# Gated sigmoid kernel: splitting of the second tile's load and the last tile's store, and where odd tiles wait for their output slot

A Trainium2 kernel in Tile, reviewed for correctness before it was run.

## The reference

~~~python
import numpy as np
def setup_inputs():
    return {
        "x": np.random.randn(8192, 8192).astype(np.float32),
    }
def reference(x: np.ndarray) -> np.ndarray:
    a, b = np.split(x, 2, axis=-1)
    return a * (1 / (1 + np.exp(-b)))
import numpy as _np_drawn
_drawn = setup_inputs
def setup_inputs():
    _np_drawn.random.seed(32211537)
    return _drawn()
~~~

## The kernel before

This version passed the check below.

~~~python
from contextlib import ExitStack
import concourse.bass as bass
import concourse.tile as tile
from concourse import mybir
from concourse._compat import with_exitstack
def _tiles(ctx, tc, x, out):
    nc = tc.nc
    P = nc.NUM_PARTITIONS
    fp32 = mybir.dt.float32
    SIG = mybir.ActivationFunctionType.Sigmoid
    n_rows, n_cols = x.shape
    half = n_cols // 2
    R = 2
    SLOTS = 2
    n_tiles = n_rows // (P * R)
    x_t = x.rearrange("(n p r) m -> n p (r m)", p=P, r=R)
    out_t = out.rearrange("(n p r) m -> n p (r m)", p=P, r=R)
    pool = ctx.enter_context(tc.tile_pool(name="io", bufs=1))
    xs = [pool.tile([P, R * n_cols], fp32, name=f"x_sb{k}") for k in range(SLOTS)]
    os = [pool.tile([P, R * half], fp32, name=f"o_sb{k}") for k in range(SLOTS)]
    whole = [(0, 8)]
    rows = [(0, 4), (4, 8)]
    fourths = [(0, 2), (2, 4), (4, 6), (6, 8)]
    loads = [whole] * n_tiles
    works = [whole] * n_tiles
    stores = [whole] * n_tiles
    behind = [0] * n_tiles
    loads[0] = stores[0] = stores[-1] = rows
    works[0] = works[-1] = fourths
    behind[-1] = 1
    def meet(a, b):
        return a[0] < b[1] and b[0] < a[1]
    traced = [[] for _ in range(SLOTS)]
    load_of, mul_of, store_of = {}, {}, {}
    def place(i, ins, *needs):
        kept = {n.ins.name for n in needs}
        for e in traced[i % SLOTS]:
            if e.ins.name not in kept:
                tc.declare_no_dep(ins.ins, e.ins, reason="follows from the waits that are kept")
        traced[i % SLOTS].append(ins)
        tc.keep_in_program_order(ins)
        return ins
    def load(i):
        for lo, hi in loads[i]:
            c = slice(lo * n_cols // 4, hi * n_cols // 4)
            ins = nc.sync.dma_start(out=xs[i % SLOTS][:, c], in_=x_t[i, :, c])
            free = [m for w, m in mul_of.get(i - SLOTS, []) if meet(w, (lo, hi))]
            load_of.setdefault(i, []).append(((lo, hi), place(i, ins, *free)))
    def store(i, lo, hi):
        c = slice(lo * half // 4, hi * half // 4)
        ins = nc.scalar.dma_start(out=out_t[i, :, c], in_=os[i % SLOTS][:, c])
        done = [m for w, m in mul_of[i] if meet(w, (lo, hi))]
        store_of.setdefault(i, []).append(((lo, hi), place(i, ins, *done)))
    def work(i, lo, hi):
        rows = xs[i % SLOTS].rearrange("p (r h m) -> p r h m", r=R, h=2)
        packed = os[i % SLOTS].rearrange("p (r m) -> p r m", r=R)
        if hi - lo == 4 * R:
            r, c = slice(0, R), slice(0, half)
        else:
            r = slice(lo // 4, lo // 4 + 1)
            c = slice(lo % 4 * half // 4, (lo % 4 + hi - lo) * half // 4)
        b = rows[:, r, 1, c]
        landed = [s for w, s in load_of[i] if meet(w, (lo, hi))]
        sig = place(i, nc.scalar.activation(out=b, in_=b, func=SIG), *landed)
        mul = nc.vector.tensor_mul(out=packed[:, r, c], in0=rows[:, r, 0, c], in1=b)
        gone = [s for w, s in store_of.get(i - SLOTS, []) if meet(w, (lo, hi))]
        mul_of.setdefault(i, []).append(((lo, hi), place(i, mul, sig, *gone)))
    for i in range(SLOTS):
        load(i)
    for i in range(n_tiles):
        due = list(stores[i])
        for k, (lo, hi) in enumerate(works[i]):
            work(i, lo, hi)
            ready = works[i][k - behind[i]][1] if k >= behind[i] else 0
            while k < len(works[i]) - 1 and due and due[0][1] <= ready:
                store(i, *due.pop(0))
        if i + SLOTS < n_tiles:
            load(i + SLOTS)
        for lo, hi in due:
            store(i, lo, hi)
def _launch_early(nc):
    SP = mybir.EngineType.SP
    entry, body = (b.instructions for b in nc.main_func.blocks[:2])
    load = next(i for i in body if i.engine == SP and i.opcode == "DMACopy")
    assert not load.sync_info.on_wait
    body.remove(load)
    where = next(k for k, i in enumerate(entry) if i.engine == SP and i.opcode == "Drain")
    entry.insert(where, load)
def _close_on_sync(nc):
    SP, POOL = mybir.EngineType.SP, mybir.EngineType.Pool
    ACT = mybir.EngineType.Activation
    block = nc.main_func.blocks[2].instructions
    waits = block[0]
    assert waits.engine == SP and waits.opcode == "Drain" and len(waits.sync_info.on_wait) > 1
    pool = [i for i in block if i.engine == POOL]
    drain1, gather1, release1, reset, clear, drain2, gather2, release2 = pool
    assert reset.is_reset_sema and clear.opcode == "ISA"
    others = [i for i in block[1:] if i.engine != POOL]
    arrive = [i for i in others[: len(others) // 2] if i.opcode == "Drain"]
    assert len(arrive) == 4
    body = nc.main_func.blocks[1].instructions
    last = [i for i in body if i.engine == ACT and i.opcode == "DMACopy"][-1].sync_info.on_update[0].id
    final = [w for w in waits.sync_info.on_wait if w.id == last]
    assert len(final) == 1
    def event(engine, wait, update=()):
        return mybir.InstEventSemaphore(
            name=nc.get_next_instruction_name(),
            engine=engine,
            debug=waits.debug,
            sync_info=mybir.SyncInfo(on_wait=[wait], on_update=list(update)),
        )
    n = len(block)
    for lo, hi in ((reset.reset_range_start, last), (last + 1, reset.reset_range_stop)):
        if lo < hi:
            nc.gpsimd.sem_clear(range(lo, hi))
    clears = block[n:]
    assert clears and all(i.opcode == "ISA" for i in clears)
    back = mybir.SyncUpdate(
        sync_type="semaphore",
        id=last,
        ant_name=final[0].ant_name,
        update_mode="sem-sub-imm",
        update_value=final[0].wait_value,
        update_reg=None,
    )
    block[:] = [
        *arrive,
        drain1,
        gather1,
        *(event(POOL, w) for w in waits.sync_info.on_wait if w.id != last),
        reset,
        *clears,
        drain2,
        event(SP, final[0], [back]),
    ]
@with_exitstack
def kernel_body(
    ctx: ExitStack,
    tc: tile.TileContext,
    x: bass.AP,
    out: bass.AP,
):
    nc = tc.nc
    with ExitStack() as pools:
        _tiles(pools, tc, x, out)
    tc.close()
    tc.compile()
    _launch_early(nc)
    _close_on_sync(nc)
_INS = ['x']
_OUTS = [((8192, 4096), 'float32')]
def kernel(**inputs):
    import numpy as _np
    import concourse.bacc as _bacc
    import concourse.tile as _tile
    from concourse import mybir as _mybir
    from concourse.bass_utils import run_bass_kernel_spmd as _run
    nc = _bacc.Bacc("TRN2", target_bir_lowering=False, num_devices=1)
    arrays, args = {}, []
    for name in _INS:
        a = _np.ascontiguousarray(inputs[name])
        if a.dtype.kind in "iu":
            a = a.astype(_np.int64)
        arrays[f"in_{name}_dram"] = a
        args.append(nc.dram_tensor(f"in_{name}_dram", a.shape, _mybir.dt.from_np(a.dtype), kind="ExternalInput").ap())
    for i, (shape, dtype) in enumerate(_OUTS):
        dt = _mybir.dt.from_np(_np.dtype(dtype))
        args.append(nc.dram_tensor(f"out_{i}_dram", shape, dt, kind="ExternalOutput").ap())
    with _tile.TileContext(nc) as tc:
        kernel_body(tc, *args)
    r = _run(nc, [arrays], core_ids=[0])
    got = tuple(r.results[0][f"out_{i}_dram"] for i in range(len(_OUTS)))
    return got[0]
~~~

## The change

The kernel streams 32 tiles of 128 partitions by two rows through two input slots and two output slots. It computes `a * sigmoid(b)` and prunes every dependency that already follows from a kept one. The change loads tile 1 in two partition halves and cuts the second half of the last tile's store in two, so that the final transfer is shorter. For odd unsplit tiles it also moves the wait for the output slot from the multiply to the sigmoid ahead of it, leaving the multiply to wait only on that sigmoid.

~~~diff
--- before.py
+++ after.py
@@ -5,8 +5,9 @@
 from concourse._compat import with_exitstack
 def _tiles(ctx, tc, x, out):
     nc = tc.nc
     P = nc.NUM_PARTITIONS
+    DEP = mybir.DependencyInfo(mybir.DependencyClass.Sync, mybir.DependencyReason.DATA)
     fp32 = mybir.dt.float32
     SIG = mybir.ActivationFunctionType.Sigmoid
     n_rows, n_cols = x.shape
     half = n_cols // 2
@@ -24,11 +25,14 @@
     loads = [whole] * n_tiles
     works = [whole] * n_tiles
     stores = [whole] * n_tiles
     behind = [0] * n_tiles
-    loads[0] = stores[0] = stores[-1] = rows
+    split = [1] * n_tiles
+    loads[0] = stores[0] = rows
     works[0] = works[-1] = fourths
+    stores[-1] = [(0, 4), (4, 6), (6, 8)]
     behind[-1] = 1
+    split[1] = 2
     def meet(a, b):
         return a[0] < b[1] and b[0] < a[1]
     traced = [[] for _ in range(SLOTS)]
     load_of, mul_of, store_of = {}, {}, {}
@@ -42,11 +46,13 @@
         return ins
     def load(i):
         for lo, hi in loads[i]:
             c = slice(lo * n_cols // 4, hi * n_cols // 4)
-            ins = nc.sync.dma_start(out=xs[i % SLOTS][:, c], in_=x_t[i, :, c])
             free = [m for w, m in mul_of.get(i - SLOTS, []) if meet(w, (lo, hi))]
-            load_of.setdefault(i, []).append(((lo, hi), place(i, ins, *free)))
+            step = P // split[i]
+            for p in (slice(k, k + step) for k in range(0, P, step)):
+                ins = nc.sync.dma_start(out=xs[i % SLOTS][p, c], in_=x_t[i, p, c])
+                load_of.setdefault(i, []).append(((lo, hi), place(i, ins, *free)))
     def store(i, lo, hi):
         c = slice(lo * half // 4, hi * half // 4)
         ins = nc.scalar.dma_start(out=out_t[i, :, c], in_=os[i % SLOTS][:, c])
         done = [m for w, m in mul_of[i] if meet(w, (lo, hi))]
@@ -60,12 +66,18 @@
             r = slice(lo // 4, lo // 4 + 1)
             c = slice(lo % 4 * half // 4, (lo % 4 + hi - lo) * half // 4)
         b = rows[:, r, 1, c]
         landed = [s for w, s in load_of[i] if meet(w, (lo, hi))]
-        sig = place(i, nc.scalar.activation(out=b, in_=b, func=SIG), *landed)
+        gone = [s for w, s in store_of.get(i - SLOTS, []) if meet(w, (lo, hi))]
+        by_sigmoid = i % 2 == 1 and len(works[i]) == 1
+        needs = [*landed, *(gone if by_sigmoid else ())]
+        sig = place(i, nc.scalar.activation(out=b, in_=b, func=SIG), *needs)
         mul = nc.vector.tensor_mul(out=packed[:, r, c], in0=rows[:, r, 0, c], in1=b)
-        gone = [s for w, s in store_of.get(i - SLOTS, []) if meet(w, (lo, hi))]
-        mul_of.setdefault(i, []).append(((lo, hi), place(i, mul, sig, *gone)))
+        if by_sigmoid:
+            for s in gone:
+                tc.add_manual_dep(sig.ins, s.ins.name, DEP, reason="frees the output slot")
+        place(i, mul, sig, *(() if by_sigmoid else gone))
+        mul_of.setdefault(i, []).append(((lo, hi), mul))
     for i in range(SLOTS):
         load(i)
     for i in range(n_tiles):
         due = list(stores[i])
~~~

## The check

The check is the build for the chip, then a run in the instruction-level simulator with its race detector on. The run must end, and the outputs must be finite and agree with the reference within bounds. The ways it can end:

A. it passes
B. a data race: two accesses to the same memory (SBUF, PSUM or DRAM) that nothing orders, a PSUM bank conflict among them
C. a semaphore race: a wait that different increments can meet, or an increment or clear that is not ordered with a wait and can change what the wait sees
D. deadlock or hang: instructions wait on each other for ever, whether the build finds the cycle, the simulator stops, or the run times out
E. NaN or inf turns up in an output or on the way
F. wrong values: finite, but they differ from the reference by more than the check allows
G. a read of memory that was never written or still holds another tile's data, or an access out of bounds
H. the build refuses the kernel: no space, an operand or instruction that the hardware rules do not allow, or a check of the builder such as low-precision accumulation
I. the chip stops the program with an error

## The review, before the run

**Output slots `os[k]` (highest risk).** `store(i-2)` reads the slot and `mul(i)` overwrites it.
- For odd `i` from 3 to 29, `place(i, mul, sig, ...)` now declares the multiply free of the store. The order must come from `tc.add_manual_dep(sig.ins, s.ins.name, DEP, ...)`.
- The edge runs from the dependent instruction to the earlier one, with class `Sync`. `sig(i)` on ScalarE therefore waits for the store's completion semaphore, and `mul` waits for `sig`, which is kept in its `needs`. The chain store → sig → mul is complete.
- The store is issued from the ScalarE queue, but its completion belongs to a DMA processor. Queue order alone would not cover it, and the `Sync` class is what asks for the semaphore wait.
- Tile 1 has no earlier store. Tile 31 has four pieces, so `by_sigmoid` is false and its multiplies keep `gone`. Even tiles are unchanged.

**Deadlock.** ScalarE order is sig(1), store(1), sig(2), store(2), sig(3). The wait of sig(3) is on store(1), issued three places earlier, which needs only mul(1). No edge points forward.

**Input slots `xs[k]`.**
- `load(1)` writes partitions 0–63 and 64–127 of the whole width, so nothing stays unwritten.
- Both halves are recorded under `(0, 8)`. `landed` therefore holds both, and sig(1) waits for both.
- mul(1) reads the `a` half behind sig(1). Declaring the two loads independent is right, since they are disjoint.
- load(3) waits for mul(1), as before. `split` is 1 for every other tile, so `slice(0, 128)` equals the old `:`.

**Last store.**
- The pieces cover columns 0–4096, 4096–6144 and 6144–8192 of the 8192-column slot.
- With `behind[-1] = 1`, `(0, 4)` goes out after the third piece of work, when `ready` is 4. The other two go out after the fourth. Each keeps the multiplies it meets.

**DMA semaphores.** The extra load shifts a round-robin over eight lanes. In program order, load `i` is transfer 2i+1 for `i` ≥ 2 and store `i` is 2i+6 for 1 ≤ `i` ≤ 28.
- The Trainium skill's DMA page warns that two transfers in flight on one semaphore can meet each other's waits, so these reuses were checked:
  - load(i) → load(i+4): the later load waits for mul(i+2), which follows sig(i).
  - Odd store(i) → store(i+4): sig(i+2) has waited on the same queue.
  - Even store(i) → store(i+4): mul(i+2) has waited, and store(i+4) waits for the later mul(i+4).
  - First half of load(0) → store(1), and first half of load(1) → store(2): sig(0) and sig(1) waited on ScalarE.
  - Second half of load(0) → load(4), and second half of load(1) → load(5): ordered by mul(2) and mul(3).
  - Tail: load(28) → store(30), store(26) → first piece, load(29) → second piece, store(27) → third piece. Each predecessor was waited for by tile 28 or 29.

**Closing sequence.**
- `last` is taken from the last ScalarE DMA, now the third piece. Under this lane order its semaphore carries nine transfers, so the wait and the subtraction are 144.
- Earlier waits on that lane sit on ScalarE and VectorE before the third piece is issued, so SP's subtraction follows them all.
- Pool still waits for the other semaphores and gathers the arrivals before clearing. Both clear ranges exclude `last`.
- `_launch_early` still finds the first load of tile 0, which has no wait.

**Other checks.**
- Space is 2 × 64 KiB + 2 × 32 KiB = 192 KiB per partition, under the roughly 208 KiB that the skill's SBUF page gives.
- Several waits on one instruction are not new: mul(2) already waited on its sigmoid and two stores.
- Arithmetic, dtypes and output coverage are unchanged.

**Least trust.** The `add_manual_dep` line deserves it. If that edge produced no semaphore wait, the multiply would race the store with nothing else to order it. Its argument order and class fit its use here.

Chances: A 0.88, B 0.05, C 0.02, D 0.02, E 0.002, F 0.005, G 0.005, H 0.015, I 0.003.

Forecast: A.

## The result

The version passed the check.

## An earlier try

An earlier version of this change failed with a data race:

~~~text
RaceCondition: Single-core race (core 0)
WRITE(o_sb1_61) without proper synchronization with prior op READ(o_sb1_61) that updates DMAHW7_49 to 16, but this WRITE only waited on DMAHW7_49 >= 0. The prior op is SDMA packets on HWDGE queue of Activation (qActDynamicHW) engines 0,1,2,3,4,5,6,7,8,9,10,11,12,13,14,15 (#2 on engine 0).
Prior Instruction I-80 : ACT DMACopy wait:S[DVE_49]>=5 out=[dt.float32@out_0_dram_set+1048576:[[8192, 128], [1, 8192]]] in=[dt.float32@o_sb1_61_set:[[8192, 128], [1, 8192]]] queue=qActDynamicHW mode=Copy oob_is_err=True cce_op=AluOpType.bypass single_packet=False ant_dge_precooked=True  update:S[DMAHW7_49]+=16
Current Instruction I-86 : DVE TensorTensor wait:S[Activation_49]>=7 out=[dt.float32@o_sb1_61_set:[[8192, 128], [1, 8192]]] in=[dt.float32@x_sb1_59_set:[[16384, 128], [8192, 2], [1, 4096]], dt.float32@x_sb1_59_set+4096:[[16384, 128], [8192, 2], [1, 4096]]] op=AluOpType.mult  update:S[DVE_49]++1
~~~

From that version to this one:

~~~diff
--- before.py
+++ after.py
@@ -69,7 +69,8 @@
         landed = [s for w, s in load_of[i] if meet(w, (lo, hi))]
         gone = [s for w, s in store_of.get(i - SLOTS, []) if meet(w, (lo, hi))]
         by_sigmoid = i % 2 == 1 and len(works[i]) == 1
-        sig = place(i, nc.scalar.activation(out=b, in_=b, func=SIG), *landed)
+        needs = [*landed, *(gone if by_sigmoid else ())]
+        sig = place(i, nc.scalar.activation(out=b, in_=b, func=SIG), *needs)
         mul = nc.vector.tensor_mul(out=packed[:, r, c], in0=rows[:, r, 0, c], in1=b)
         if by_sigmoid:
             for s in gone:
~~~

## Which parts matter

Each of these was run through the same check:

- the change without its part at lines 46 to 48 (from `ins = nc.sync.dma_start(out=xs[i % SLOTS][:, c], in_=x_t[i, :, c])`) of the kernel before: passed the check

## Why

The riskiest place is the output slot of the odd, unsplit tiles. A store reads the slot, and the multiply two tiles later overwrites it. After the change that multiply no longer keeps the store: `place(i, mul, sig, *(() if by_sigmoid else gone))` keeps only the sigmoid and declares every other pair independent. The order must therefore run from store to sigmoid to multiply.

Two lines build the first link.
- `tc.add_manual_dep(sig.ins, s.ins.name, DEP, reason="frees the output slot")` adds the edge. The sigmoid touches only the input slot and the store reads only the output slot, so they share no memory that would relate the two.
- `needs = [*landed, *(gone if by_sigmoid else ())]` puts the store among the names that `place` keeps. Otherwise the loop `if e.ins.name not in kept:` calls `tc.declare_no_dep` on this same pair.

The earlier try decides this. It differs only in that `place` for the sigmoid received `*landed` alone. The manual edge was present, and the race detector still reported a write that "only waited on DMAHW7_49 >= 0".

The trips can be counted. The store I-80 starts at output element 1048576, which is 256 rows of 4096, so it is tile 1's store. It waits for `S[DVE_49]>=5`, which is four multiplies of tile 0 and one of tile 1. The multiply I-86 waits only for `S[Activation_49]>=7`: four sigmoids of tile 0 and one each of tiles 1, 2 and 3. It is tile 3's multiply. It did wait for its sigmoid, but that sigmoid carried no wait for the store.

So a manual edge did not survive a declaration that the same pair is independent. How the builder resolves the two inside is not shown. Nor does any run drop the manual edge and keep `needs`. By reading, that version would lose the order too, because keeping a pair in `place` adds no edge (not run).

Issue order on ScalarE would not have helped. The store leaves from that queue, but its data is read by DMA engines later. The Trainium skill's page "DMA: Bandwidth & Descriptors" says only the full semaphore increment shows that a transfer has finished.

No deadlock arises. In ScalarE's code order store(1) comes before sig(2), store(2) and sig(3). The waiter sig(3) looks back to store(1), which needs only mul(1).

The split load of tile 1 is safe because both halves are recorded under `(0, 8)`. `landed` then holds both, and the sigmoid waits for both. The version without this split also passed, so the split is not needed for correctness. The two passing versions issue different numbers of loads, so the pass does not hang on one exact count of transfers.

The three-piece last store follows its multiplies through `done`. With `behind[-1]` of 1, `(0, 4)` goes out after the third piece of work, when `ready` is 4. The two others go out after the loop.

The closing code reads its semaphore and value from the program, through `last` and `final[0].wait_value`, so one more store changes no hand-written number. Which DMA semaphore each transfer uses in the final version is not printed.

## On a chip

The pass does not show on a chip that the hand-rebuilt ending in `_close_on_sync` and the load moved ahead by `_launch_early` behave well at real launch and exit, nor that the split load or the moved wait saves time. No chip run or timing is shown; this rests on the code alone.

## The review in hindsight

The forecast was right, and the review pointed at the right area: it named the `add_manual_dep` line as the one to trust least and asked whether a semaphore wait would come out of it.

Its reason for closing the doubt was incomplete. It wrote that "the `Sync` class is what asks for the semaphore wait" and that "Its argument order and class fit its use here". The earlier try had the same line with the same arguments and raced. What decided the matter was `needs`, which keeps the store out of the `declare_no_dep` loop for the sigmoid. The review never mentions that, although `place` shows it: each pair not in `kept` is declared independent.

The semaphore lane table is also weaker than it reads. It puts the first half of load(0) and store(1) on one lane, which would bring store(1) to 32. In the earlier try, store(1) brought `DMAHW7_49` to 16, so there it was the first on its lane. The assumed round-robin in program order does not match that version.

## What to carry to other kernels

When a kernel both removes dependencies in bulk and adds some by hand, check each hand-made edge against the removal list. Here an explicit edge gave no wait while the same pair was also declared independent. When a wait is moved from one instruction to an earlier one, follow the whole chain and confirm that each link exists and is kept by the pruning code. Do not count issue order on one queue as completion of a DMA.
